# A change to a kernel

A Trainium2 kernel in Tile. Each change is traced through the code before it is run; then its result is given, and at the end why.

## The inputs

From the reference program:

~~~python
D_MODEL = 1024
BATCH = 1
SEQ = 1024
DEPTH = 1
GRID_W = 64
CTX_LEN = 256
N_FOURIER_GROUPS = 4
FOURIER_GROUP_DIM = 128
FOURIER_WIDTH = N_FOURIER_GROUPS * FOURIER_GROUP_DIM
DN_HEADS = 8
DN_HEAD_DIM = 128
DN_WIDTH = DN_HEADS * DN_HEAD_DIM
DN_CONV = 3
DN_CHUNK = 64
N_DIR = 2
N_BRANCH = 2
D_FF = 2816
FFN_CONV = 3
NORM_EPS = 1e-6
L2_EPS = 1e-6
OFF_F = 0
OFF_Q = OFF_F + FOURIER_WIDTH
OFF_K = OFF_Q + DN_WIDTH
OFF_V = OFF_K + DN_WIDTH
OFF_Z = OFF_V + DN_WIDTH
OFF_B = OFF_Z + DN_WIDTH
OFF_A = OFF_B + N_DIR * DN_HEADS
OFF_G = OFF_A + N_DIR * DN_HEADS
IN_WIDTH = OFF_G + N_BRANCH * D_MODEL
kernel_name = "hybrid_fourier_deltanet_convffn_dit"
_drawn_inputs = setup_inputs
def setup_inputs(seed: int = 0) -> dict:
    key = jax.random.key(seed)
    ks = jax.random.split(key, 24)
    nrm = lambda k, shape, scale: jax.random.normal(k, shape, jnp.float32) * scale
    gain = lambda k, n: 1.0 + nrm(k, (DEPTH, n), 0.02)
    x = nrm(ks[0], (BATCH, SEQ, D_MODEL), 1.0)
    c = nrm(ks[1], (BATCH, D_MODEL), 1.0)
    ctx = nrm(ks[2], (BATCH, CTX_LEN, D_MODEL), 1.0)
    c_ctx = nrm(ks[3], (D_MODEL,), 1.0)
    w_ada = nrm(ks[4], (DEPTH, D_MODEL, 6 * D_MODEL), 0.5 * D_MODEL ** -0.5)
    b_ada = nrm(ks[5], (DEPTH, 6 * D_MODEL), 0.01)
    norm_pre_mix = gain(ks[6], D_MODEL)
    norm_post_mix = gain(ks[7], D_MODEL)
    norm_pre_ffn = gain(ks[8], D_MODEL)
    norm_post_ffn = gain(ks[9], D_MODEL)
    w_in = nrm(ks[10], (DEPTH, D_MODEL, IN_WIDTH), D_MODEL ** -0.5)
    conv_qkv = nrm(ks[11], (DEPTH, DN_CONV, 3 * DN_WIDTH), DN_CONV ** -0.5)
    a_log = jnp.log(jax.random.uniform(ks[12], (DEPTH, N_DIR, DN_HEADS), jnp.float32, 1.0, 16.0))
    dt = jnp.exp(jax.random.uniform(ks[13], (DEPTH, N_DIR, DN_HEADS), jnp.float32,
                                    math.log(1e-3), math.log(1e-1)))
    dt_bias = dt + jnp.log(-jnp.expm1(-dt))
    dn_norm = gain(ks[14], DN_HEAD_DIM)
    w_fourier = nrm(ks[15], (DEPTH, FOURIER_WIDTH, D_MODEL), FOURIER_WIDTH ** -0.5)
    w_dn = nrm(ks[16], (DEPTH, DN_WIDTH, D_MODEL), DN_WIDTH ** -0.5)
    w_out = nrm(ks[17], (DEPTH, D_MODEL, D_MODEL), D_MODEL ** -0.5)
    w_up = nrm(ks[18], (DEPTH, D_MODEL, 2 * D_FF), D_MODEL ** -0.5)
    conv_ffn = nrm(ks[19], (DEPTH, FFN_CONV, FFN_CONV, D_FF), 1.0 / FFN_CONV)
    w_down = nrm(ks[20], (DEPTH, D_FF, D_MODEL), D_FF ** -0.5)
    return {"x": x, "c": c, "ctx": ctx, "c_ctx": c_ctx, "w_ada": w_ada, "b_ada": b_ada,
            "norm_pre_mix": norm_pre_mix, "norm_post_mix": norm_post_mix,
            "norm_pre_ffn": norm_pre_ffn, "norm_post_ffn": norm_post_ffn,
            "w_in": w_in, "conv_qkv": conv_qkv, "a_log": a_log, "dt_bias": dt_bias,
            "dn_norm": dn_norm, "w_fourier": w_fourier, "w_dn": w_dn, "w_out": w_out,
            "w_up": w_up, "conv_ffn": conv_ffn, "w_down": w_down}
def setup_inputs(seed=0):
    import zlib
    import numpy as np
    out = dict(_drawn_inputs(seed))
    spreads = {}
    factors = {'ctx': 7.279,
     'c_ctx': 8.0,
     'b_ada': 3.65,
     'norm_pre_mix': 6.765,
     'norm_post_mix': 8.0,
     'norm_pre_ffn': 23.582,
     'norm_post_ffn': 32.267,
     'dn_norm': 8.0}
    for name, (base, spread) in spreads.items():
        noise = np.random.default_rng([zlib.crc32(name.encode()), seed]).standard_normal(out[name].shape)
        drawn = base * np.exp(spread * noise) if base else spread * noise
        out[name] = __import__('jax').numpy.asarray(drawn.astype(out[name].dtype))
    for name, factor in factors.items():
        out[name] = (out[name] * factor).astype(out[name].dtype)
    return out
~~~

## The kernel

This version passes the check below. Parts that the changes do not touch are left out, as marked.

~~~python
import heapq
import math
import numpy as np
import concourse.bass as bass
import concourse.tile as tile
from concourse import mybir
F32 = mybir.dt.float32
F32R = mybir.dt.float32r
AF = mybir.ActivationFunctionType
ALU = mybir.AluOpType
PSUM = bass.MemoryType.PSUM
DRAM = bass.MemoryType.DRAM
P = 128
T = 1024
TC = 256
D = 1024
KT = D // P
NH = 8
NF = 4
DFF = 2816
NC_FF = DFF // P
EPS = 1e-6
# ... lines 23 to 28 stand in the diff
    out, cur = [], None
    for tok in side.replace("(", " ( ").replace(")", " ) ").split():
        if tok == "(":
            cur = []
        elif tok == ")":
            out.append(cur)
            cur = None
        elif cur is None:
            out.append([tok])
        else:
            cur.append(tok)
    return out
def _rearranged(arr, pattern, sizes):
    lhs, rhs = (_groups(p_) for p_ in pattern.split("->"))
    dims, names = [], []
    for g, n in zip(lhs, arr.shape):
        known = math.prod(sizes[x] for x in g if x in sizes)
        for x in g:
            dims.append(sizes[x] if x in sizes else n // known if len(g) > 1 else n)
            names.append(x)
    arr = arr.reshape(dims).transpose([names.index(x) for g in rhs for x in g])
    flat, i = [], 0
    for g in rhs:
        flat.append(math.prod(arr.shape[i:i + len(g)]))
# ... lines 53 to 83 stand in the diff
        self.slot, self.arr, self.dtype, self.chain, self.region = slot, arr, dtype, chain, region
    @property
    def shape(self):
        return self.arr.shape
# ... lines 88 to 94 stand in the diff
        new, shared = _rearranged(self.arr, pattern, sizes)
        return self._next(new, ("rearrange", (pattern,), sizes), None if shared else self.arr)
    def broadcast_to(self, shape):
        return self._next(np.broadcast_to(self.arr, shape), ("broadcast_to", (list(shape),), {}))
    def bitcast(self, dtype):
        return self._next(self.arr, ("bitcast", (dtype,), {}), dtype=dtype)
    def resolve(self):
        ap = self.slot.get()
        for name, args, kw in self.chain:
# ... lines 104 to 122 stand in the diff
        self.prog, self.name, self.real = prog, name, real
# ... lines 124 to 130 stand in the diff
    try:
        return np.shares_memory(a, b, max_work=2000)
    except Exception:
        return True
class Program:
    LAT = {("PE", "DVE"): 200, ("PE", "ACT"): 200, ("DVE", "PE"): 256, ("ACT", "PE"): 281}
    def __init__(self, tc):
# ... lines 138 to 150 stand in the diff
        n = math.prod(shape[1:])
        ins = [x for x in list(args[1:]) + list(kw.values()) if isinstance(x, View)]
        psum = any(v.slot.space == PSUM for v in ins)
        if eng == "PE":
            if method == "transpose":
                return args[1].shape[0] * 2 / 2.4
            rhs = args[2]
            n = max(math.prod(rhs.shape[1:]), math.prod(args[1].shape[1:]))
            return n * (1 if rhs.dtype == F32R and n >= 256 else 4) / 2.4 + 2
        if eng == "DVE":
            if method == "reciprocal":
                return 65 + 6.3 * n
            ptr = any(v.shape[-1] == 1 and v.arr.size <= P for v in ins) and method in ("tensor_scalar", "scalar_tensor_tensor")
            fast = method in ("tensor_copy", "tensor_scalar") and not psum and out.slot.space != PSUM
            return 66 + n / (1.92 if fast else 0.96) + (61 if ptr else 0)
        if eng == "ACT":
            aps = any(isinstance(kw.get(x), View) for x in ("scale", "bias", "accum_out"))
            return (51 if psum else 93) + n * 0.833 + (93 if aps else 0)
        if eng == "POOL":
            if method == "memset":
                return 36 + 0.83 * n
            if kw.get("op") == ALU.pow:
                return 300 + 165 * n
            if method == "tensor_copy":
                return 119 + 3.33 * n
            if method == "affine_select":
                return 1060
            return 140 + 2.12 * n
        run = 1
        view = out if isinstance(out, View) else args[1]
        if isinstance(view, View):
            a_ = view.arr
            for d in range(a_.ndim - 1, -1, -1):
                if a_.shape[d] > 1 and a_.strides[d] != run:
                    break
                run *= a_.shape[d]
# ... lines 187 to 255 stand in the diff
        todo, order = [o for o in nodes if not left[o]], []
        while todo:
            o = todo.pop()
            order.append(o)
            for q in o.succs:
                left[q] -= 1
                if not left[q]:
                    todo.append(q)
# ... lines 264 to 293 stand in the diff
                if can[n]:
                    t = free[n]
                elif wait[n]:
                    t = max(free[n], wait[n][0][0])
                else:
                    continue
                if best is None or t < best[0]:
                    best = (t, n)
            t, n = best
            while wait[n] and wait[n][0][0] <= t + AHEAD:
                _, c, o = heapq.heappop(wait[n])
                heapq.heappush(can[n], (-o.rank, c, o))
            o = heapq.heappop(can[n])[2]
            t = max(t, o.ready)
            o.start = t
# ... lines 309 to 340 stand in the diff
        if o.eng == q.eng and o.eng != "SP":
            return 0.0 if o.eng == "PE" else 127.0
# ... lines 343 to 367 stand in the diff
    wst = pool("wst", bufs=3)
    def cload(name, shape=None, src=None):
        src = a[name] if src is None else src
        t = const.tile(list(shape or src.shape), F32, name=f"c_{name}")
# ... lines 372 to 374 left out
        return psum.tile(shape, F32, tag=tag, name=name, bufs=2 if tag == "pp" else 1)
# ... lines 376 to 388 left out
    def split_half(src, h, l, name, eng=None):
        w = wst.tile([P, HALF], F32, tag="w", name=f"w_{name}", bufs=2)
        sp.dma_start(w, src)
        split(h, l, w, se, eng)
    def weights(src, name, eng=None):
        parts = []
        for o in range(0, src.shape[-1], HALF):
            h = wst.tile([P, HALF], F32R, tag="h", name=f"h_{name}{o}")
            l = wst.tile([P, HALF], F32R, tag="l", name=f"l_{name}{o}")
            split_half(src[:, o:o + HALF], h, l, f"{name}{o}", eng)
            parts.append((h, l))
# ... lines 400 to 404 left out
    def product(pt, wl, rhs, nk=KT):
# ... lines 406 to 413 left out
    def split(h, l, src, eng_h=None, eng_l=None):
        if eng_h is se:
# ... lines 416 to 420 left out
    hH = [hx.tile([P, T], F32R, name=f"hH{k}") for k in range(KT)]
    hL = [hx.tile([P, T], F32R, name=f"hL{k}") for k in range(KT)]
    dp = pool("delta", bufs=1, side="right")
    bufs = {"qT": 2, "kT": 3, "F": 2, "LT": 4, "th": 2,
            "N": 4, "qh": 2, "S": 4, "R": 2, "vt": 3}
    dp.sizes = {None: T, "th": HALF, "CL": HALF, "K1": HALF, "K2": HALF, "BT": HALF, "tmp": 256,
                "S": P, "R": P, "vt": P}
    def dt(tag, name, shape=(P, T), dtype=F32):
        return dp.tile(list(shape), dtype, tag=tag, name=name, bufs=bufs.get(tag, 1))
# ... lines 430 to 434 left out
    def rms(xt, name, junk):
        ss = const.tile([P, 1], F32, tag="ss", name=f"ss_{name}", bufs=4)
        se.activation(junk, xt, AF.Square, accum_out=ss)
        ve.tensor_scalar(ss, ss, 1.0 / D, EPS, op0=ALU.mult, op1=ALU.add)
        po.tensor_tensor(ss, ss, mhalf[:, 0:1], op=ALU.pow)
        return ss
    def normed(src, name, tags):
        xs = []
        for i, tag in enumerate(tags):
            xt = dt(tag, f"{name}{i}")
            sp.dma_start(xt, src[i * P:(i + 1) * P, :])
            ss = rms(xt, f"{name}{i}", dt("kn", f"junk_{name}{i}"))
            ve.tensor_scalar(xt, xt, ss, None, op0=ALU.mult)
            xs.append(xt)
        return xs
    def transposed(xn, k, name, tag):
        pt = ps(tag, [P, HALF], f"tr_{name}{k}")
        for i, x_ in enumerate(xn):
# ... lines 453 to 455 left out
    hcp = pool("hc", bufs=1, side="right")
# ... lines 457 to 462 left out
    mod = const.tile([P, 16, 2], F32, name="mod")
# ... lines 464 to 466 left out
    for k in range(KT):
        for half in range(2):
            w = dt("N", f"wada{k}_{half}")
            sp.dma_start(w, a["w_ada"][k * P:(k + 1) * P, half * 1024:(half + 1) * 1024])
            for j in range(8):
                te.matmul(pm_[:, half * 8 + j, :], w[:, j * P:(j + 1) * P], s[:, k, :],
                          start=k + half + j == 0, stop=k == KT - 1 and half * 8 + j == 15)
# ... lines 474 to 480 stand in the diff
        split(hcH[k // 4][:, k % 4, :], hcL[k // 4][:, k % 4, :], xt)
    def hidden_x():
        for g in range(2):
            hs = slice(g * HALF, (g + 1) * HALF)
            xs = normed(a["x"][hs, :], f"x{g}", (["LT"] * 4, ["F", "F", "qh", "qh"])[g])
            for k in range(KT):
                pt = transposed(xs, k, f"x{g}", XY[k % 4])
                xt = dt("th", f"xm{k}{g}", (P, HALF))
                se.activation(xt, pt, AF.Identity, scale=mod[:, 8 + k, 0:1], bias=mod[:, k, 0:1])
                split(hH[k][:, hs], hL[k][:, hs], xt, ve, (ve, po)[k % 2])
# ... lines 491 to 499 left out
    def decays():
        ba = dt("CL", "ba", (P, NCH, 32))
        wba = weights(a["wi"][0], "ba")
        rows = dt("qT", "barows", (32, T))
        rowc = dt("K2", "barowc", (32, TC))
        pt = ps("pp", [P, HALF], "ba_c")
# ... lines 506 to 516 left out
        gc = dt("F", "gc", (P, 2, NH, NCH))
# ... lines 518 to 569 left out
    def silu_of_half(acc, name):
        n = acc.shape[-1]
        for o in range(0, n, HALF):
            part = acc[:, o:min(o + HALF, n)]
            th_ = dt("th", f"{name}_{o}", part.shape)
# ... lines 575 to 583 left out
    def squares(src, name, tags):
        ssq = const.tile([P, 8], F32, tag="ssq", name=f"ssq_{name}", bufs=3)
        for g in range(2):
# ... lines 587 to 590 left out
            for i in range(4):
                se.activation(pt[:, i, :], pt[:, i, :], AF.Square, accum_out=ssq[:, g * 4 + i:g * 4 + i + 1])
# ... lines 593 to 681 left out
    def merge_blocks(name, LTs, bk, k2):
# ... lines 683 to 694 left out
        for u in range(NU):
            for q in range(2):
                lo, hi = bnd[2 * q], bnd[2 * q + 1]
# ... lines 698 to 708 left out
        for u in range(NU):
            for q in range(2):
                lo, hi = bnd[2 * q], bnd[2 * q + 1]
                te.matmul(pb[lo, u, :], f1[lo, u, :], am[lo, u, :], start=True, stop=True)
                te.matmul(pb[hi, u, :], b2_[hi, u, :], am[hi, u, :], start=True, stop=True)
        for q in range(2):
            lo, hi = bnd[2 * q], bnd[2 * q + 1]
# ... lines 716 to 766 left out
    def step(name, d, S, kT, kn, vn, N, c1, egl_, etl_, qh=None, QKT=None, oo=None, add=False, last=False):
# ... lines 768 to 797 left out
    def prepare_ctx(p, kT, rk, qT, qn):
        made = {}
# ... lines 800 to 814 left out
    def scan_ctx(p, kT, rk, qT, qn, vT, co, cols, fl, N):
        kn, vn = tokens(kT, vT, f"c{p}")
        c1, eglc, etlc = co[3], cols(egl), cols(etl)
        for hh in range(4):
            S = [None, None]
# ... lines 820 to 831 left out
    def proj_rows(wl, rhs, name, use, nk=KT):
        for g in range(2):
            pt = bank([P, HALF], f"p_{name}{g}")
            product(pt, wl, rhs(g), nk)
            use(g, slice(g * HALF, (g + 1) * HALF), pt)
    def proj_one(h, which, src):
        dst = dt(("qT", "kT", "vT")[which], f"{'qkv'[which]}T{h}")
        wl = weights(src, f"x{which}_{h}")
        w3 = convw[:, which * 8 + h, :]
        edge = const.tile([P, 1], F32, tag="edge", name=f"edge{which}_{h}", bufs=2)
# ... lines 842 to 850 left out
        proj_rows(wl, hxh, f"x{which}_{h}", taps)
        silu_of_half(dst, f"th{which}_{h}")
# ... lines 853 to 860 left out
    def grow_rows(h):
        return lambda d: grd3[d * 8 + h:d * 8 + h + 1, 0:8, :].rearrange("o c j -> o (c j)").broadcast_to([P, T])
# ... lines 863 to 867 left out
    def scan_head(h, kT, rk, qT, qn, vT, co, cols, fl, N):
# ... lines 869 to 871 left out
        for d in range(2):
            qh = dt("qh", f"qh{h}_{d}")
# ... lines 874 to 876 left out
            qhs.append(qh)
        S = []
        for d in range(2):
            s0 = dt_s(f"S0_{h}{d}")
            sp.dma_start(s0, sd_[d, h])
            S.append(s0)
        oo = dt("oo", f"oo{h}")
        c1 = co[3]
        for t in range(8):
            for d in range(2):
                u = t if d == 0 else 7 - t
                us = slice(u * P, (u + 1) * P)
                S[d] = step(f"x{h}_{t}{d}", d, S[d], kT[:, us], kn[:, us], vn[:, us], N[d][:, u, :],
                            c1[:, d, u:u + 1], egl[:, d, h, u:u + 1], etl[:, d, h, u:u + 1],
                            qhs[d][:, us], qks[d][:, u, :], oo[:, us], add=t >= 4, last=t == 7)
# ... lines 892 to 896 left out
        pt = ps("Y1", [8, P], f"rst{h}")
# ... lines 898 to 901 left out
    gd = dram.tile([2, KT, P, T], F32, name="gd")
    fts = {}
    def side(kind, n):
        wl = weights(a["wi"][{"z": 29, "g1": 45, "g0": 37, "f": 25}[kind] + n], f"{kind}_{n}", po)
        if kind == "f":
            fts[n] = dt(("kT", "qT", "vT", "F")[n], f"ft{n}")
        def keep(g, hs, pt):
            if kind == "f":
                se.activation(fts[n][:, hs], pt, AF.Copy)
                return
            t_ = dt("th", f"{kind}h{n}{g}", (P, HALF))
            if kind == "z":
                se.activation(t_, pt, AF.Copy, scale=0.5)
                sp.dma_start(zd[n, :, hs], t_)
            else:
                se.activation(t_, pt, AF.Tanh, scale=0.5)
                sp.dma_start(gd[int(kind[1]), n, :, hs], t_)
        proj_rows(wl, hxh, f"{kind}_{n}", keep)
    stages = [(f"c{p}", kq_ctx, v_ctx, prepare_ctx, scan_ctx, p) for p in range(2)]
    stages += [(f"x{h}", kq_head, v_head, prepare_head, scan_head, h) for h in range(NH)]
    made, vals, prep, blocks, merged = {}, {}, {}, {}, {}
# ... lines 923 to 928 left out
    def project_kq(i):
        made[i] = stages[i][1](stages[i][5])
# ... lines 931 to 934 left out
    def ready_up(i):
        prep[i] = stages[i][3](stages[i][5], *made[i])
# ... lines 937 to 940 left out
    def merge(i):
        co, _, fl = prep[i]
        merged[i] = merge_blocks(stages[i][0], fl[1], co[2], blocks.pop(i))
    rest = [("z", h) for h in range(NH)] + [(f"g{e}", k) for k in range(KT) for e in (1, 0)]
    def sides(n):
        for _ in range(min(n, len(rest))):
            side(*rest.pop(0))
    project_kq(0)
    hidden_x()
    decays()
# ... lines 951 to 962 stand in the diff
    for i, (name, _, _, _, scan, n) in enumerate(stages):
        ready_up(i + 1)
        co, cols, fl = prep.pop(i)
        scan(n, *made.pop(i), vals.pop(i), co, cols, fl, merged.pop(i))
# ... lines 967 to 972 left out
        if i >= 8:
            side("f", 2 * i - 16)
            side("f", 2 * i - 15)
    ffd = dram.tile([NF, P, T], F32, name="ffd")
    cosn = [dt("F", f"cos{i}", (P, 2, HALF)) for i in range(2)]
# ... lines 978 to 989 left out
    for g4 in range(NF):
# ... lines 991 to 994 left out
        rev = ft[:, T - 1:HALF:-1]
# ... lines 996 to 1005 left out
        pt = ps("pd", [1, P], f"mid{g4}")
# ... lines 1007 to 1020 left out
        ve.tensor_tensor(fo[:, T - 1:HALF:-1], pa_[:, 1:HALF], bs[:, 1:HALF], op=ALU.add)
        sp.dma_start(ffd[g4, :, 0:HALF], fo[:, 0:HALF])
        sp.dma_start(ffd[g4, :, HALF + 1:T], fo[:, HALF + 1:T])
# ... lines 1024 to 1031 stand in the diff
    mp = pool("mH", bufs=17, side="right")
    def m_tile(p_, name, dtype=F32R):
        return p_.tile([P, HALF], dtype, tag="m", name=name)
    def half_rows(tiles):
        return lambda g: (lambda k: (tiles[k][0][:, g * HALF:(g + 1) * HALF], tiles[k][1][:, g * HALF:(g + 1) * HALF]))
    ozp = pool("oz", bufs=1, side="right")
    oz = [(ozp.tile([P, T], F32R, name=f"ozH{h}"), ozp.tile([P, T], F32R, name=f"ozL{h}")) for h in range(NH)]
    zt = pool("zt", bufs=2, side="right")
# ... lines 1040 to 1052 left out
    def gate_product(kind, n):
        e = int(kind[1])
        wl = weights(a["wi"][(37, 45)[e] + n], f"g{e}_{n}")
# ... lines 1056 to 1059 left out
        proj_rows(wl, hxh, f"g{e}_{n}", keepg)
    for h in range(NH):
        for _ in range(-(-len(rest) // (NH - h))):
            gate_product(*rest.pop(0))
        for g in range(2):
            gated(h, g)
    close(zt)
    close(hx)
    fp = pool("fp", bufs=1)
    fHL = []
    for g4 in range(NF):
        h_, l_ = fp.tile([P, T], F32R, name=f"fH{g4}"), fp.tile([P, T], F32R, name=f"fL{g4}")
        lf = fp.tile([P, T], F32, tag="lf", name=f"lf{g4}", bufs=1)
        for lo, hi in ((0, HALF), (HALF + 1, T)):
            sp.dma_start(lf[:, lo:hi], ffd[g4, :, lo:hi])
        ve.tensor_copy(lf[:, HALF:HALF + 1], fcol[:, g4:g4 + 1])
        split(h_, l_, lf, ve, po)
        fHL.append((h_, l_))
    yt = pool("yt", bufs=2, side="right")
    grow = dram.tile([2, D], F32, name="grow")
    mod2 = const.tile([P, 16], F32, name="mod2")
    def modulation(i):
        acc = yt.tile([P, D], F32, tag="acc", name=f"acc_ada{i}", bufs=1)
        for k in range(KT):
            w = yt.tile([P, D], F32, tag="wa", name=f"wada2_{i}_{k}", bufs=2)
            sp.dma_start(w, a["w_ada"][k * P:(k + 1) * P, i * D:(i + 1) * D])
# ... lines 1086 to 1089 left out
        for g in range(2):
            hs = slice(g * HALF, (g + 1) * HALF)
            b = yt.tile([1, HALF], F32, tag="b", name=f"bada2_{i}{g}", bufs=2)
            sp.dma_start(b, a["b_ada"][:, i * D + g * HALF:i * D + (g + 1) * HALF])
# ... lines 1094 to 1112 left out
    for k in range(KT):
        wl = weights(a["wd"][k], f"d{k}")
        def used(g, hs, pt):
# ... lines 1116 to 1118 left out
        proj_rows(wl, half_rows(oz), f"d{k}", used)
        if k % 2:
            modulation(2 + k // 2)
    close(yt)
    close(ozp)
    lp = pool("mL", bufs=17, side="right")
    mH, mL = [[None] * 2 for _ in range(KT)], [[None] * 2 for _ in range(KT)]
    wop = pool("wo", bufs=1, side="right")
    gt = pool("gt", bufs=2, side="right")
    wo = []
    for k in range(KT):
# ... lines 1130 to 1141 left out
        h_, l_ = wop.tile([P, D], F32R, name=f"woH{k}"), wop.tile([P, D], F32R, name=f"woL{k}")
        fill(h_, l_, a["wo"][k * P:(k + 1) * P, :], f"wo{k}")
        wo.append((h_, l_))
    close(gt)
    close(fp)
    x1d = dram.tile([T, D], F32, name="x1d")
    wp = pool("wp", bufs=2, side="right")
    g1r = wp.tile([P, D], F32, name="g1r", bufs=1)
    sp.dma_start(g1r, grow[0:1, :].broadcast_to([P, D]))
    h2H, h2L = [[None] * 2 for _ in range(KT)], [[None] * 2 for _ in range(KT)]
    def post(y2, res, grow_, name, pl, tags=("jk", "pt"), nb=2):
        sq = const.tile([P, 2], F32, tag="sq", name=f"sq_{name}", bufs=4)
        for g in range(2):
            se.activation(pl.tile([P, HALF], F32, tag=tags[0], name=f"jk_{name}{g}", bufs=nb), y2[g], AF.Square,
                          accum_out=sq[:, g:g + 1])
        ve.tensor_tensor(sq[:, 0:1], sq[:, 0:1], sq[:, 1:2], op=ALU.add)
        ve.tensor_scalar(sq[:, 0:1], sq[:, 0:1], 1.0 / D, EPS, op0=ALU.mult, op1=ALU.add)
        po.tensor_tensor(sq[:, 1:2], sq[:, 0:1], mhalf[:, 0:1], op=ALU.pow)
        for g in range(2):
            hs = slice(g * HALF, (g + 1) * HALF)
            t_ = pl.tile([P, HALF], F32, tag=tags[1], name=f"pt_{name}{g}", bufs=nb)
            ve.scalar_tensor_tensor(t_, y2[g], sq[:, 1:2], grow_[:, hs], op0=ALU.mult, op1=ALU.mult)
            ve.tensor_tensor(res[:, hs], res[:, hs], t_, op=ALU.add)
    xn = []
    for t in range(8):
        xt = wp.tile([P, D], F32, tag="xt", name=f"xr{t}", bufs=6)
        sp.dma_start(xt, a["x"][t * P:(t + 1) * P, :])
        pts = [bank([P, HALF], f"wo{t}{g}") for g in range(2)]
        n = 0
        for k in range(KT):
            ts_ = slice((t % 4) * P, (t % 4 + 1) * P)
            for m_, w_ in ((mH[k][t // 4], wo[k][0]), (mH[k][t // 4], wo[k][1]), (mL[k][t // 4], wo[k][0])):
                for g in range(2):
                    te.matmul(pts[g], m_[:, ts_], w_[:, g * HALF:(g + 1) * HALF], start=n == 0, stop=n == 23)
# ... lines 1176 to 1183 stand in the diff
        if t % 4 == 3:
            g = t // 4
            def dst(k):
                h2H[k][g] = m_tile(mp, f"h2H{k}{g}")
                h2L[k][g] = m_tile(lp, f"h2L{k}{g}")
                return h2H[k][g], h2L[k][g]
            for k in range(KT):
                pt = transposed(xn[-4:], k, f"h2{g}", ("pd", "pm")[k % 2])
                hh = wp.tile([P, HALF], F32, tag="hh", name=f"hh{k}{g}")
                se.activation(hh, pt, AF.Identity, scale=mod2[:, 8 + k:9 + k], bias=mod2[:, k:k + 1])
# ... lines 1194 to 1201 stand in the diff
    fpl = pool("ffn", bufs=2, side="right")
    cf = fpl.tile([P, NC_FF, 9], F32, name="cf", bufs=1)
    sp.dma_start(cf, a["cf"])
    ve.tensor_scalar(cf, cf, 0.5, None, op0=ALU.mult)
    apad = [fpl.tile([P, GR + 2, GW + 2], F32, name=f"apad{i}", bufs=1) for i in range(2)]
# ... lines 1207 to 1210 left out
    def up_a(c):
# ... lines 1212 to 1216 left out
        acc = fpl.tile([P, GR, GW], F32, tag="acc", name=f"acc{c}")
# ... lines 1218 to 1224 left out
        th_ = fpl.tile([P, T], F32, tag="th", name=f"th{c}", bufs=1)
# ... lines 1226 to 1228 left out
    def up_u(c, acc):
        wl = weights(a["wu"][NC_FF + c], f"uu{c}")
        gH = fpl.tile([P, T], F32R, tag="gH", name=f"gH{c}", bufs=4)
        gL = fpl.tile([P, T], F32R, tag="gL", name=f"gL{c}", bufs=4)
        def use(g, hs, pt):
            ve.tensor_tensor(acc[:, hs], acc[:, hs], pt, op=ALU.mult)
            split(gH[:, hs], gL[:, hs], acc[:, hs], se, po)
        proj_rows(wl, h2, f"uu{c}", use)
        return gH, gL
    groups = [3, 3, 3, 3, 3, 3, 2, 2]
    def down(first, gs, i0):
        ws = []
        for i in range(len(gs)):
            h_, l_ = dwp.tile([P, D], F32R, tag="h", name=f"wdH{i0 + i}"), dwp.tile([P, D], F32R, tag="l", name=f"wdL{i0 + i}")
            fill(h_, l_, a["wn"][(i0 + i) * P:(i0 + i + 1) * P, :], f"wn{i0 + i}")
            ws.append((h_, l_))
        for t in range(8):
            pts = [ps(f"{'XY'[g]}{t % 2}", [P, HALF], f"dn{i0}_{t}{g}") for g in range(2)]
            n, last = 0, 3 * len(gs) - 1
            ts_ = slice(t * P, (t + 1) * P)
            for i in range(len(gs)):
                for m_, w_ in ((gs[i][0], ws[i][0]), (gs[i][0], ws[i][1]), (gs[i][1], ws[i][0])):
                    for g in range(2):
                        te.matmul(pts[g], m_[:, ts_], w_[:, g * HALF:(g + 1) * HALF], start=n == 0, stop=n == last)
                    n += 1
            for g in range(2):
                hs = slice(g * HALF, (g + 1) * HALF)
                if first:
                    se.activation(y2[t][:, hs], pts[g], AF.Copy)
                else:
                    ve.tensor_tensor(y2[t][:, hs], y2[t][:, hs], pts[g], op=ALU.add)
    rota[0] = ["pp"]
    accs, gs, gi, i0 = {}, [], 0, 0
    for c in range(NC_FF + 1):
        if c < NC_FF:
            accs[c] = up_a(c)
        if c >= 1:
            gs.append(up_u(c - 1, accs.pop(c - 1)))
            if len(gs) == groups[gi]:
                down(gi == 0, gs, i0)
                i0 += len(gs)
                gs, gi = [], gi + 1
    g2r = fpl.tile([P, D], F32, tag="th", name="g2r", bufs=1)
    sp.dma_start(g2r, grow[1:2, :].broadcast_to([P, D]))
# ... lines 1273 to 1279 stand in the diff
    ident = np.eye(P)
    upper = (j[:, None] <= j[None, :]).astype(np.float64)
    lower = (j[:, None] >= j[None, :]).astype(np.float64)
    ang = 2 * np.pi * ((j[:, None] * j[None, :]) % P) / P
    sc = 1.0 / math.sqrt(T * P)
    cst = np.concatenate([ident, upper, lower, np.cos(ang) * sc, np.sin(ang) * sc], 1)
    t = np.arange(HALF)
    an = 2 * np.pi * ((t[:, None] * t[None, :]) % T) / T
# ... lines 1288 to 1291 left out
def _layout(i):
# ... lines 1293 to 1296 left out
    col = lambda v: np.ascontiguousarray(v.reshape(-1, P).T)
    w_in = f("w_in")[0]
    order = [w_in[:, 4608:4736]]
    for h in range(NH):
        for base in (1536, 2560, 512):
            order.append(w_in[:, base + h * P:base + (h + 1) * P])
    order += [w_in[:, 0:512], w_in[:, 3584:4608], w_in[:, 4640:6688]]
    arr = {
        "x": f("x")[0], "ctx": f("ctx")[0],
        "cc": np.ascontiguousarray(np.stack([f("c")[0].reshape(KT, P).T, f("c_ctx").reshape(KT, P).T], -1)),
# ... lines 1307 to 1312 left out
        "dn": f("dn_norm")[0].reshape(P, 1),
        "wf": ctile(f("w_fourier")[0]), "wd": ctile(f("w_dn")[0]), "wo": f("w_out")[0],
        "wu": ctile(f("w_up")[0]), "wn": f("w_down")[0],
        "cf": np.ascontiguousarray(f("conv_ffn")[0].reshape(9, NC_FF, P).transpose(2, 1, 0)),
# ... lines 1317 to 1331 stand in the diff
    arrays = _layout(inputs)
    nc = _build(arrays)
    r = _run(nc, [{f"in_{k}_dram": v for k, v in arrays.items()}], core_ids=[0])
    return r.results[0]["out_0_dram"].reshape(1, T, D)
~~~

## The check

Each version is built for the chip and then run in the instruction-level simulator with its race detector on. The run must end, and the outputs must be finite and agree with the reference within bounds. A version can fail by a data race, a semaphore race, a deadlock, NaN or inf, wrong values, a read of memory that it has not written, or a refusal by the build. The simulator fills memory that was never written with NaN and refuses most reads of bytes that still belong to an earlier tile. Tile gives a tile its slot at its first write; tiles of one tag take their slots in the order in which the code first writes them, while other ready work may be reordered; a deadlock over slots is found when the kernel is built.

## Change 1, to the kernel above

~~~diff
--- before.py
+++ after.py
@@ -23,6 +23,7 @@
 SIDES = (2, 2, 1, 1, 1, 1, 1, 1, 1, 1)
 AHEAD = 50
 HALF = 512
+WORDS = 53200
 GW = 64
 GR = T // GW
 def _groups(side):
@@ -53,31 +54,18 @@
         i += len(g)
     new = arr.reshape(flat)
     return new, np.may_share_memory(new, arr)
+class Region:
+    def __init__(self, size):
+        self.size, self.addr, self.tile, self.memory = size, None, None, {}
 class Slot:
-    def __init__(self, pool, key, bufs, args, kw, shape):
-        self.pool, self.key, self.bufs, self.args, self.kw = pool, key, bufs, args, kw
+    def __init__(self, prog, space, region, shape, dtype, name):
+        self.prog, self.space, self.region, self.shape, self.dtype, self.name = prog, space, region, shape, dtype, name
         self.arr = np.empty(shape, np.int8)
-        self.tile, self.reads, self.writes, self.ops, self.gate = None, [], [], [], None
+        self.tile, self.reads, self.writes, self.first = None, [], [], []
+        self.used = []
     def get(self):
         if self.tile is None:
-            shape, dtype = self.args
-            fixed = self.prog.fixed.get(self.key)
-            if fixed is None:
-                self.tile = self.pool.tile(shape, dtype, **self.kw)
-            else:
-                i = self.turn % len(fixed)
-                if not isinstance(fixed[i], tuple):
-                    fixed[i] = (fixed[i](), dtype)
-                t = fixed[i]
-                assert t[1] == dtype
-                if self.space == DRAM:
-                    self.tile = t[0]
-                else:
-                    self.tile = t[0][0:shape[0], 0:math.prod(shape[1:])]
-                    if len(shape) > 2:
-                        names = "abcd"[:len(shape) - 1]
-                        self.tile = self.tile.rearrange(f"p ({' '.join(names)}) -> p {' '.join(names)}",
-                                                        **dict(zip(names, shape[1:])))
+            self.tile = self.prog.place(self)
         return self.tile
 class View:
     def __init__(self, slot, arr, dtype, chain=(), region=None):
@@ -88,7 +76,8 @@
     def span(self):
         return self.arr if self.region is None else self.region
     def _next(self, arr, step, region=None, dtype=None):
-        return View(self.slot, arr, dtype or self.dtype, self.chain + (step,), self.region if self.region is not None else region)
+        return View(self.slot, arr, dtype or self.dtype, self.chain + (step,),
+                    self.region if self.region is not None else region)
     def __getitem__(self, i):
         return self._next(self.arr[i], ("__getitem__", (i,), {}))
     def rearrange(self, pattern, **sizes):
@@ -104,19 +93,26 @@
             ap = getattr(ap, name)(*args, **kw)
         return ap
 class Pool:
-    def __init__(self, prog, pool, name, bufs, space):
-        self.prog, self.pool, self.name, self.bufs, self.space = prog, pool, name, bufs, space
-        self.sizes = {None: HALF} if space == PSUM else {}
+    def __init__(self, prog, name, bufs, space, side):
+        self.prog, self.name, self.bufs, self.space, self.side = prog, name, bufs, space, side
+        self.sizes, self.tags, self.turn, self.owned = {}, {}, {}, []
+    def region(self, size):
+        r = Region(size)
+        self.owned.append(r)
+        return r
     def tile(self, shape, dtype, tag=None, name=None, bufs=None):
-        n = bufs or self.bufs
-        kw = {"name": name}
-        if tag is not None:
-            kw["tag"] = tag
-        if bufs is not None:
-            kw["bufs"] = bufs
-        slot = Slot(self.pool, None if tag is None else (self.name, tag), n, (list(shape), dtype), kw, tuple(shape))
-        slot.prog, slot.space, slot.size = self.prog, self.space, self.sizes.get(tag, self.sizes.get(None))
-        self.prog.made(slot)
+        size = math.prod(shape[1:])
+        if tag is None:
+            region = self.region(size)
+        else:
+            if tag not in self.tags:
+                self.tags[tag] = [self.region(self.sizes.get(tag, size)) for _ in range(bufs or self.bufs)]
+            i = self.turn.get(tag, 0)
+            self.turn[tag] = i + 1
+            region = self.tags[tag][i % len(self.tags[tag])]
+            region.size = max(region.size, size)
+        slot = Slot(self.prog, self.space, region, tuple(shape), dtype, name)
+        self.prog.slots.append(slot)
         return View(slot, slot.arr, dtype)
 class Engine:
     def __init__(self, prog, name, real):
@@ -124,7 +120,10 @@
     def __getattr__(self, method):
         return lambda *args, **kw: self.prog.record(self, method, args, kw)
 class Op:
-    __slots__ = ("eng", "method", "args", "kw", "cost", "preds", "succs", "n", "ready", "rank", "start", "slot", "done")
+    __slots__ = ("eng", "method", "args", "kw", "cost", "preds", "succs", "n", "ready", "rank", "start", "at", "ins")
+    def __init__(self, eng=None, method=None, args=(), kw=None, n=-1, cost=0.0):
+        self.eng, self.method, self.args, self.kw, self.n, self.cost = eng, method, args, kw, n, cost
+        self.preds, self.succs, self.ready, self.start = {}, [], 0.0, None
 def _meet(a, b):
     if not np.may_share_memory(a, b):
         return False
@@ -138,13 +137,50 @@
         self.tc, nc = tc, tc.nc
         self.eng = {n: Engine(self, n, e) for n, e in (("PE", nc.tensor), ("DVE", nc.vector), ("ACT", nc.scalar),
                                                        ("POOL", nc.gpsimd), ("SP", nc.sync))}
-        self.ops, self.tags, self.turns, self.fixed, self.recording = [], {}, {}, {}, False
-    def made(self, slot):
-        if slot.key is not None:
-            slot.turn = self.turns.get(slot.key, 0)
-            self.turns[slot.key] = slot.turn + 1
-            if self.recording:
-                self.tags.setdefault(slot.key, []).append(slot)
+        self.ops, self.slots, self.events, self.live = [], [], [], []
+    def pool(self, name, bufs=1, space=None, side="left"):
+        p = Pool(self, name, bufs, space, side)
+        if space is None:
+            self.events.append((True, p))
+        return p
+    def close(self, p):
+        self.events.append((False, p))
+    def lay_out(self):
+        stacks = {"left": [], "right": []}
+        self.words = top = 0
+        for opened, p in self.events:
+            mine = stacks[p.side]
+            if not opened:
+                assert mine.pop() is p
+                continue
+            at = sum(r.size for q in mine for r in q.owned)
+            mine.append(p)
+            for r in p.owned:
+                r.addr = at if p.side == "left" else WORDS - at - r.size
+                at += r.size
+            used = sum(r.size for st in stacks.values() for q in st for r in q.owned)
+            assert used <= WORDS, (p.name, used, [(q.name, sum(r.size for r in q.owned)) for st in stacks.values() for q in st])
+    def place(self, slot):
+        r, shape = slot.region, slot.shape
+        if slot.space == DRAM:
+            if r.tile is None:
+                r.tile = self.real[DRAM].tile(list(shape), slot.dtype, name=slot.name)
+            return r.tile
+        if slot.space == PSUM:
+            if r.tile is None:
+                r.tile = self.real[PSUM].tile([P, HALF], F32, name=slot.name)
+            t, at = r.tile, 0
+        else:
+            if slot.dtype not in r.memory:
+                self.count += 1
+                r.memory[slot.dtype] = self.tc.nc.alloc_sbuf_tensor_at(
+                    f"m{self.count}", [P, r.size], slot.dtype, offset=self.base + r.addr * 4, align_bytes=4).ap()
+            t, at = r.memory[slot.dtype], 0
+        t = t[0:shape[0], at:at + math.prod(shape[1:])]
+        if len(shape) > 2:
+            names = "abcd"[:len(shape) - 1]
+            t = t.rearrange(f"p ({' '.join(names)}) -> p {' '.join(names)}", **dict(zip(names, shape[1:])))
+        return t
     def cost(self, eng, method, args, kw):
         out = args[0] if args else kw["out"]
         shape = out.shape
@@ -187,69 +223,64 @@
         total = math.prod(shape) * 4
         return max(60.0, total / 359.0 * (1 if run * 4 >= 512 else 2))
     def record(self, engine, method, args, kw):
-        if not self.recording:
-            return self.issue(engine, method, args, kw)
-        op = Op()
-        op.eng, op.method, op.args, op.kw = engine.name, method, args, kw
-        op.preds, op.succs, op.n, op.done = {}, [], len(self.ops), False
-        op.cost = self.cost(engine.name, method, args, kw)
+        op = Op(engine.name, method, args, kw, len(self.ops), self.cost(engine.name, method, args, kw))
         out = args[0] if args else kw["out"]
-        outs = [v for v in (out, kw.get("accum_out")) if isinstance(v, View)]
-        ins = [v for k_, v in list(enumerate(args[1:])) + list(kw.items())
-               if isinstance(v, View) and k_ not in ("out", "accum_out")]
-        for v in ins:
-            self.access(op, v, False)
-        for v in outs:
-            self.access(op, v, True)
+        for k_, v in list(enumerate(args[1:])) + list(kw.items()):
+            if isinstance(v, View) and k_ not in ("out", "accum_out"):
+                self.access(op, v, False)
+        for v in (out, kw.get("accum_out")):
+            if isinstance(v, View):
+                self.access(op, v, True)
         self.ops.append(op)
     def access(self, op, view, write):
         slot = view.slot
         span = slot.arr if slot.space == PSUM else view.span()
         hit = False
-        if slot.space != DRAM or not write:
-            for o, a_ in slot.writes:
-                if o is not op and _meet(a_, span):
-                    op.preds[o] = True
-                    hit = True
+        for o, a_ in slot.writes if slot.space != DRAM or not write else ():
+            if o is not op and _meet(a_, span):
+                op.preds[o] = hit = True
+        for o, a_ in slot.reads if write else ():
+            if o is not op and _meet(a_, span):
+                op.preds[o] = hit = True
         if write:
-            for o, a_ in slot.reads:
-                if o is not op and _meet(a_, span):
-                    op.preds[o] = True
-                    hit = True
             if span.size == slot.arr.size and slot.space != DRAM:
                 slot.writes, slot.reads = [], []
             slot.writes.append((op, span))
         else:
             slot.reads.append((op, span))
-        if not hit and not any(o is op for o, _ in slot.ops):
-            slot.ops.append((op, True))
-        else:
-            slot.ops.append((op, False))
+        if not hit:
+            slot.first.append(op)
+        slot.used.append(op)
+    def gates(self):
+        nodes, live, last = [], [], {}
+        for slot in self.slots:
+            if not slot.used:
+                continue
+            g, r = Op(), slot.region
+            if slot.space is None:
+                lo, hi = r.addr, r.addr + r.size
+                old = [e for e in live if e[0] < hi and lo < e[1]]
+                live = [e for e in live if not (lo <= e[0] and e[1] <= hi)]
+                live.append((lo, hi, slot, g))
+            else:
+                old = [last[r]] if r in last else []
+                last[r] = (0, 0, slot, g)
+            for _, _, s_, g_ in old:
+                g.preds[g_] = True
+                for o in s_.used:
+                    g.preds[o] = True
+            for o in slot.first:
+                if o not in g.preds:
+                    o.preds[g] = True
+            nodes.append(g)
+        return nodes
     def issue(self, engine, method, args, kw):
         real = lambda v: v.resolve() if isinstance(v, View) else v
         return getattr(engine.real, method)(*[real(v) for v in args], **{k_: real(v) for k_, v in kw.items()})
-    def flush(self):
-        ops, nodes = self.ops, []
-        for slots in self.tags.values():
-            gate = None
-            for i, slot in enumerate(slots):
-                if not slot.ops:
-                    continue
-                g = Op()
-                g.eng, g.cost, g.preds, g.succs, g.n, g.done = None, 0.0, {}, [], -1, False
-                if gate is not None:
-                    g.preds[gate] = True
-                if i >= slot.bufs:
-                    for o, _ in slots[i - slot.bufs].ops:
-                        g.preds[o] = True
-                for o, first in slot.ops:
-                    if first:
-                        o.preds[g] = True
-                gate = g
-                nodes.append(g)
-        nodes += ops
+    def schedule(self):
+        ops = self.ops
+        nodes = self.gates() + ops
         for o in nodes:
-            o.preds = {p_: True for p_ in o.preds if not p_.done}
             for p_ in o.preds:
                 p_.succs.append(o)
         left = {o: len(o.preds) for o in nodes}
@@ -264,30 +295,27 @@
         assert len(order) == len(nodes), "the recorded order cannot be met"
         for o in reversed(order):
             o.rank = o.cost + max((q.rank + self.lat(o, q) for q in o.succs), default=0.0)
-            o.ready = 0.0
         left = {o: len(o.preds) for o in nodes}
         free = {n: 0.0 for n in self.eng}
         wait, can = {n: [] for n in self.eng}, {n: [] for n in self.eng}
-        count, dma = 0, 0.0
+        count, dma, hw = 0, 0.0, 0.0
         issued = []
-        def release(o):
-            nonlocal count
-            work = [o]
-            while work:
-                o_ = work.pop()
-                if o_.eng is None:
-                    for q in o_.succs:
-                        settle(q, o_.ready, o_, work)
-                else:
-                    count += 1
-                    heapq.heappush(wait[o_.eng], (o_.ready, count, o_))
-        def settle(q, t, o, work):
+        def settle(q, t, work):
             q.ready = max(q.ready, t)
             left[q] -= 1
             if not left[q]:
                 work.append(q)
-        for o in [o for o in nodes if not left[o]]:
-            release(o)
+        def release(work):
+            nonlocal count
+            while work:
+                o = work.pop()
+                if o.eng is None:
+                    for q in o.succs:
+                        settle(q, o.ready, work)
+                else:
+                    count += 1
+                    heapq.heappush(wait[o.eng], (o.ready, count, o))
+        release([o for o in nodes if not left[o]])
         for _ in range(len(ops)):
             best = None
             for n in self.eng:
@@ -309,32 +337,50 @@
             issued.append(o)
             if n == "SP":
                 free[n] = t + 60
-                dma = max(dma, t + 1200) + o.cost
+                hw = max(hw, t + 50) + 460
+                dma = max(dma, hw + 700) + o.cost
                 end = dma
             else:
                 free[n] = end = t + o.cost
             work = []
             for q in o.succs:
-                settle(q, end + self.lat(o, q), o, work)
-            for q in work:
-                release(q)
+                settle(q, end + self.lat(o, q), work)
+            release(work)
         self.span = max(free.values())
-        for key, slots in self.tags.items():
-            if key not in self.fixed:
-                s0 = slots[0]
-                shape = s0.args[0] if s0.space == DRAM else [P, s0.size or max(math.prod(s_.args[0][1:]) for s_ in slots)]
-                make = lambda i, s0=s0, shape=shape, key=key: lambda: s0.pool.tile(
-                    shape, s0.args[1], name=f"{key[0]}_{key[1]}_{i}", bufs=1)
-                self.fixed[key] = [make(i) for i in range(s0.bufs)]
-        with self.tc.manual_schedule():
-            for o in issued:
-                self.issue(self.eng[o.eng], o.method, o.args, o.kw)
-        for o in ops:
-            o.done = True
-        for slots in self.tags.values():
-            for s_ in slots:
-                s_.ops = []
-        self.ops = []
+        return issued
+    def run(self):
+        self.lay_out()
+        issued = self.schedule()
+        tc = self.tc
+        self.real = {s: tc.alloc_tile_pool(name=n, bufs=1, space=s) for n, s in (("banks", PSUM), ("spill", DRAM))}
+        self.base, self.count = -(-tc.nc.sbuf_base // 32) * 32, 0
+        wait = mybir.DependencyInfo(mybir.DependencyClass.Sync, mybir.DependencyReason.DATA)
+        before = {}
+        with tc.manual_schedule():
+            for i, o in enumerate(issued):
+                o.at, o.ins = i, self.issue(self.eng[o.eng], o.method, o.args, o.kw).ins
+                needed, near = self.waits(o, before)
+                tc.declare_no_dep(o.ins, group="ops", keep=needed, reason="followed by operation")
+                tc.add_to_no_dep_group("ops", o.ins)
+                before[o.eng] = o.ins
+                for p in near:
+                    tc.add_manual_dep(o.ins, p.ins.name, wait)
+        for p in list(self.real.values())[::-1]:
+            p.release()
+    def waits(self, o, before):
+        last, found, every = {}, [], []
+        for g in o.preds:
+            for p in g.preds if g.eng is None else (g,):
+                if p.eng is None:
+                    continue
+                every.append(p.ins)
+                if p.eng == "SP":
+                    found.append(p)
+                elif p.eng != o.eng and (p.eng not in last or last[p.eng].at < p.at):
+                    last[p.eng] = p
+        if o.eng in before:
+            every.append(before[o.eng])
+        return every, set(found) | set(last.values())
     def lat(self, o, q):
         if q.eng is None or o.eng is None:
             return 0.0
@@ -343,25 +389,13 @@
         if o.eng == "SP":
             return 1900.0 if q.eng != "SP" else 900.0
         return self.LAT.get((o.eng, q.eng), 200.0)
-def body(tc, a, out, upto=99, dbg=None):
-    live, prog = [], Program(tc)
-    def pool(name, **kw):
-        p = tc.alloc_tile_pool(name=name, **kw)
-        live.append(p)
-        return Pool(prog, p, name, kw.get("bufs", 1), kw.get("space"))
-    def close(p):
-        live.remove(p.pool)
-        p.pool.release()
-    layer(prog, a, out, pool, close, upto, dbg)
-    for p in live[::-1]:
-        p.release()
-def layer(prog, a, out, pool, close, upto, dbg):
+def body(tc, a, out):
+    prog = Program(tc)
+    layer(prog, a, out)
+    prog.run()
+def layer(prog, a, out):
     te, ve, se, po, sp = (prog.eng[n] for n in ("PE", "DVE", "ACT", "POOL", "SP"))
-    prog.recording = True
-    dbg = dbg or {}
-    def dump(name, ap):
-        if name in dbg:
-            sp.dma_start(dbg[name], ap)
+    pool, close = prog.pool, prog.close
     const = pool("const", bufs=1)
     dram = pool("dram", bufs=1, space=DRAM)
     psum = pool("psum", bufs=2, space=PSUM)
@@ -474,7 +508,6 @@
     ve.tensor_tensor(mod, pm_, bada.rearrange("p (i o) -> p i o", o=1).broadcast_to([P, 16, 2]), op=ALU.add)
     for c in range(2):
         ve.scalar_tensor_tensor(mod[:, 8:16, c], mod[:, 8:16, c], 1.0, gpre[:, 0:8], op0=ALU.add, op1=ALU.mult)
-    dump("mod", mod)
     for k in range(KT):
         xt = xc[k // 4][:, k % 4, :]
         se.activation(xt, xt, AF.Identity, scale=mod[:, 8 + k, 1:2], bias=mod[:, k, 1:2])
@@ -951,12 +984,9 @@
     project_v(0)
     project_kq(1)
     project_v(1)
-    prog.flush()
     close(hcp)
     dp2 = pool("delta2", bufs=1, side="right")
-    for i in range(4):
-        prog.fixed[("delta", "F")].append(lambda i=i: dp2.pool.tile([P, T], F32, name=f"F2_{i}"))
-    bufs["F"] = 6
+    dp.tags["F"] += [dp2.region(T) for _ in range(4)]
     ready_up(0)
     invert(0)
     merge(0)
@@ -1024,8 +1054,6 @@
     pt = ps("pd", [P, NF], "dftn")
     te.matmul(pt, cd, asum, start=True, stop=True)
     ve.tensor_copy(fcol, pt)
-    prog.flush()
-    prog.recording = False
     close(dp2)
     close(dp)
     rota[0] = ["pp", "pp", "X0", "X1", "Y0", "Y1"]
@@ -1176,8 +1204,6 @@
                 n += 1
         post(pts, xt, g1r, f"o{t}", wp)
         sp.dma_start(x1d[t * P:(t + 1) * P, :], xt)
-        if "x1" in dbg:
-            sp.dma_start(dbg["x1"][t * P:(t + 1) * P, :], xt)
         ss = rms(xt, f"n2_{t}", wp.tile([P, D], F32, tag="junk", name=f"junk2_{t}", bufs=1))
         ve.tensor_scalar(xt, xt, ss, None, op0=ALU.mult)
         xn.append(xt)
@@ -1194,8 +1220,6 @@
                 split(*dst(k), hh, ve, po)
     close(wp)
     close(wop)
-    if upto < 6:
-        return
     yp = pool("y2", bufs=1)
     y2 = [yp.tile([P, D], F32, name=f"y2_{t}") for t in range(8)]
     dwp = pool("wd", bufs=3)
@@ -1273,7 +1297,7 @@
     for t in range(8):
         xt = fpl.tile([P, D], F32, tag="acc", name=f"xo{t}")
         sp.dma_start(xt, x1d[t * P:(t + 1) * P, :])
-        post([y2[t][:, 0:HALF], y2[t][:, HALF:D]], xt, g2r, f"f{t}", fpl, ("gH", "gL"), 4)
+        post([y2[t][:, 0:HALF], y2[t][:, HALF:D]], xt, g2r, f"f{t}", fpl, ("jk", "pt"), 1)
         sp.dma_start(out[t * P:(t + 1) * P, :], xt)
 def _consts():
     j = np.arange(P)
@@ -1317,15 +1341,14 @@
     }
     arr.update(_consts())
     return {k: np.ascontiguousarray(v) for k, v in arr.items()}
-def _build(arrays, upto=99, dbg=None):
+def _build(arrays):
     import concourse.bacc as _bacc
     nc = _bacc.Bacc("TRN2", target_bir_lowering=False, num_devices=1)
     args = {k: nc.dram_tensor(f"in_{k}_dram", v.shape, mybir.dt.from_np(v.dtype), kind="ExternalInput").ap()
             for k, v in arrays.items()}
     o = nc.dram_tensor("out_0_dram", (T, D), F32, kind="ExternalOutput").ap()
-    dd = {k: nc.dram_tensor(f"dbg_{k}", s, F32, kind="ExternalOutput").ap() for k, s in (dbg or {}).items()}
     with tile.TileContext(nc) as tc:
-        body(tc, args, o, upto, dd)
+        body(tc, args, o)
     return nc
 def kernel(**inputs):
     from concourse.bass_utils import run_bass_kernel_spmd as _run
~~~

### Trace

1. Hunks in order.
- `WORDS = 53200`: SBUF budget per partition in 4-byte words.
- `Region`, `Slot.get`: a tile is a view from `prog.place`.
- `_next`: line wrap.
- `Pool.tile`: `bufs` regions per tag, taken round robin.
- `Op.__init__`: new fields `at`, `ins`.
- `lay_out`, `place`: fixed offsets through `alloc_sbuf_tensor_at`, one tensor per region and dtype; one [128, 512] PSUM tile per region.
- `record`, `access`, `gates`: every instruction is recorded; gates go by address range.
- `schedule`: cost model; `run`, `waits`: `declare_no_dep` and `add_manual_dep` replace Tile's tracking.
- `body`, `layer`, `dump`, `upto`, `_build`: debugging removed.
- Both `flush` calls removed; `dp.tags["F"]` gains 4 regions.
- Last `post`: tags ("jk", "pt"), 1 buffer, in "ffn".

2. Offsets. 53200 × 4 = 212,800 B. The Trainium skill, "SBUF — State Buffer", gives 224 KiB active less 16 KiB scratch: 229,376 − 16,384 = 212,992 B. With a base of 16,384 the top is 229,184, 192 B inside. The value of `sbuf_base` is not printed. Regions are whole words, so `offset=self.base + r.addr * 4` is aligned for F32 and F32R.

3. Pool stacks, against `assert mine.pop() is p`. Right: delta, hc, close hc, delta2, close delta2, close delta, mH, oz, zt, close zt, yt, close yt, close oz, mL, wo, gt, close gt, wp, close wp, close wo, ffn. Left: const, wst, hx, close hx, fp, close fp, y2, wd. Each close pops its own pool.

4. Last phase in words: wst 2×512 + 3×512 + 3×512 = 4096 if HALF is the width; mH and mL 17 × 512 × 2 = 17,408; y2 8192; wd 6 × 1024 = 6144; ffn: cf 198, apad 2 × 18 × 66 = 2376, acc 2048, th 1024, gH and gL 8192, new jk and pt 1024, total 14,862. Sum 50,702 words, leaving 2498 words (9992 B) for const. Those lines are left out, so the total cannot be formed.

5. Region sizes. `self.sizes.get(tag, size)` no longer uses the `None: T` default, but `region.size = max(region.size, size)` grows each region before `lay_out` runs. F holds 2 regions, then 6; the index is `i % len(...)` at creation, and reuse is gated by address, so the jump in modulus is harmless to addressing.

6. Data dependences. `access` adds read-after-write and write-after-read predecessors; for PSUM the span is the whole tile, so bank users chain, except two readers. `waits` keeps them in `every` and adds a Sync edge to every DMA and to the last predecessor per other engine. Same-engine predecessors get no manual edge and rest on `keep=needed`; within one tile they touch the same tensor, so a tracked dependence exists to keep.

7. Reuse inside a tag. xt: t = 0..5 take regions 0..5, t = 6 takes region 0, t = 7 region 1. The gate of t = 6 holds every use of xr0, including the store to `x1d` and the transposes at t = 3. Its first writer is the DMA, which waits on PE, DVE, ACT and that store. No cycle arises, since those uses precede in program order. Closed by `for o in s_.used`.

8. Do gates chain? `g.preds[g_] = True` carries order in the model only: `waits` does `if p.eng is None: continue`, so the users of an occupant that `live` has dropped are not waited on. For a fully rewritten tile, its writers waited on the previous users, and the chain is transitive through real instructions. `live` drops an entry when `lo <= e[0] and e[1] <= hi`, even where the new tile writes only part of its region. A narrow tile in a wide region (tag "th" `part.shape`, rows [32, T] in "qT") still has a first writer gated on all old users, and the next gate waits on that writer. Transitive again, provided each link is a completion wait.

9. Is each link a completion wait across pools? After `close(dp)`, "mH", "oz" and "zt" overlay delta's bytes. Tile released the old pools in the earlier version; now `close` only appends an event. Each region gets its own `m{count}` tensor, so old and new occupants are different tensors on the same addresses. Take the split of `fH0` in fp, which lies over hx: the old users of hH include DVE writers and PE readers. The new first writer is DVE (`split(h_, l_, lf, ve, po)`); it waits on the last PE reader, which waited on the DVE writer. Closed here by the PE edge.

10. The same test where old last user and new writer share an engine. y2 lies over fp, which lay over hx. `se.activation(y2[t][:, hs], pts[g], AF.Copy)` is ACT; fp users are PE, DVE, POOL, SP: cross-engine edges. wp opens over gt and closes before ffn. `junk2_{t}` is written by ACT and never read; `jk_*` likewise. In ffn, `split(gH[:, hs], gL[:, hs], acc[:, hs], se, po)` writes gH from ACT over wo or wp bytes. From the right top: mH 8704, mL 8704, then wo 16,384 words; ffn needs 14,862, so it sits wholly inside wo, whose last users are PE. Closed by the sizes for ffn.

11. The overlay of delta. `oz` (16,384 words), `mH` (8704) and zt cover delta tiles whose last users include DVE: `ve.tensor_tensor(fo[:, T - 1:HALF:-1], pa_[...], bs[...])` reads bs last on DVE. A new DVE first writer over those bytes fails `p.eng != o.eng`, so no Sync edge is added; only `keep` and the previous instruction on the queue remain. The Trainium skill, "VectorE: DVE Perf Modes", warns that consecutive DVE instructions are not fenced without a semaphore. With the second `flush` gone, one schedule spans the boundary and the writer may issue directly behind. The writers of oz in `gated` are left out, as is the handling of aliased tensors in `keep`.

12. A printed case across dtypes: "m" in mp. `m_tile(p_, name, dtype=F32R)` admits another dtype, and `r.memory[slot.dtype]` then gives a second tensor at one address. `split(*dst(k), hh, ve, po)` writes h2H from DVE, 17 regions round robin; old users on DVE get no Sync edge, though a PE reader usually follows them.

13. DRAM. `slot.space != DRAM or not write` skips write-after-write only; reads of `x1d`, `grow`, `ffd` have their DMA writers in `found`. The earlier flush order is replaced by these edges. The last `post` with one buffer: pt for g = 1 follows the DVE read of g = 0 in the same tensor, kept through `every`. jk is ACT after ACT, same tensor.

14. Weighing. No space overflow or cycle follows from printed lines. The weak point is `waits`: same-engine predecessors reached through a gate get no Sync edge while pool overlays now put different tensors on the same bytes, with thousands of such links and no barrier left. A race there is the likeliest first failure, possible rather than certain. A build refusal over space (step 4) or aliased F32/F32R tensors ranks second.

Verdict before the run: it fails with a data race (chance of passing: 33 in 100).

### Result

The version failed with a data race.

~~~text
PsumBankConflict: PSUM bank conflict (core 0): Activation READ(sq_c00_508) and the earlier DVE READ(sq_c00_508) both use PSUM bank 7, partitions 0-31, and nothing orders them: the earlier instruction is DVE instruction #126 and engine Activation is only synchronized with DVE instructions through #122.
Prior Instruction I-922 : DVE TensorCopy out=[dt.float32@m19_100_set:[[1024, 128], [1, 80]]] in=[dt.float32@sq_c00_508_set:[[512, 128], [1, 8], [8, 10]]]  update:S[DVE_49]++1
Current Instruction I-918 : ACT Activation wait:S[PE_49]>=480 out=[dt.float32@m80_917_set+80:[[160, 128], [1, 80]]] in=[dt.float32@sq_c00_508_set+240:[[512, 128], [1, 8], [8, 10]], 0, 1, 0] func=ActivationFunctionType.Exp  update:S[Activation_49]++1
~~~

## Trying a fix

DVE TensorCopy I-922 and ACT Activation I-918 both read bank 7, at columns 0 and 240 of sq_c00_508. I-918 waits only for S[PE_49]>=480; Activation knows DVE through #122, while the copy is #126. In `access`, a read looks at `slot.writes`; `slot.reads` is scanned only `if write`. So both readers depend on the PE writer and not on each other. Step 6 saw this exception and did not judge it. Tile's own tracking ordered such pairs; the line `tc.declare_no_dep(o.ins, group="ops", keep=needed, ...)` now discards what `waits` does not list. A repair must give each PSUM reader the earlier readers as predecessors. `access` is the place, since `schedule`, `keep` and the manual edges all draw on `preds`. Different slots of one bank already meet through `gates`.

~~~diff
--- before.py
+++ after.py
@@ -240,5 +240,5 @@
             if o is not op and _meet(a_, span):
                 op.preds[o] = hit = True
-        for o, a_ in slot.reads if write else ():
+        for o, a_ in slot.reads if write or slot.space == PSUM else ():
             if o is not op and _meet(a_, span):
                 op.preds[o] = hit = True
~~~

Every pair of users of one PSUM tile now has an edge in program order, and `waits` turns the latest predecessor per other engine into a Sync edge, so the two reads cannot overlap. The new edges all run forward, so a cycle with the gates is unlikely, and no space changes. The conflict came early in the run: same-engine reuse of SBUF bytes under other tensor names, raised by step 11, may be hidden behind it. Chance of passing: 64 in 100.

The patched version passed the check.

The run confirms that the missing edge between readers was the fault and that no second one shows in the simulator; the patched version was not run on a chip. The patch cures the fault. It also orders readers on the same engine and readers in different quadrants, which `schedule` then keeps in program order; that freedom is given up. "A repair must give each PSUM reader the earlier readers as predecessors" asks for too much: only earlier readers on another engine in the same bank and quadrant need it. "Every pair of users of one PSUM tile now has an edge" is false: a write empties both lists, so pairs across it are ordered through it.

## Why change 1 failed

The rule is in the Trainium skill, "PSUM — Partial Sum Buffer": two engines on one bank and quadrant collide, reads against reads and disjoint columns included. If the reads overlap in time, a chip reports status 1004 and readers mostly get wrong data. The passing kernel's `access` had the same gap, but it only chose the issue order, and Tile's own tracking supplied the waits.

The trace in hindsight. The outcome was reached by a wrong cause. Step 14 blamed same-engine gate links over aliased SBUF tensors; the message reports two engines reading one PSUM bank. Step 6 wrote "bank users chain, except two readers" and never tested the exception. Step 14 is false in placing the weak point in `waits`: the missing edge is in `access`. The sums of steps 2 and 4 recount (192 B, 50,702 words). Steps 4, 10 and 11 rested on left-out lines, step 2 on an unprinted base. The build ran, which closes the refusal doubts of steps 4 and 14. The patched version leaves `waits` unchanged, so the simulator found no race in steps 11 and 12 there; on a chip, not run.

To carry over. When a change switches off Tile's dependence tracking and supplies its own edges, check that two readers of one PSUM bank and quadrant on different engines are ordered by semaphores, directly or through other instructions, and not only read-write and write-write pairs.
